# A change to a kernel

A Trainium2 kernel in raw Bass. Each change is traced through the code before it is run; then its result is given, and at the end why.

## The inputs

From the reference program:

~~~python
D_MODEL = 1024
BATCH = 1
SEQ = 1024
DEPTH = 2
N_A_LAYERS = DEPTH // 2
N_B_LAYERS = DEPTH - N_A_LAYERS
CONV_WIDTH = 31
N_HEADS = 8
HEAD_DIM = D_MODEL // N_HEADS // 2
V_DIM = 2 * HEAD_DIM
QK_WIDTH = N_HEADS * 2 * HEAD_DIM
V_WIDTH = N_HEADS * V_DIM
D_FF = -(-(8 * D_MODEL) // (3 * 256)) * 256
Q_BLOCK = 128
EPS = 1e-6
kernel_name = "yoco_conformer_diffattn_alibi"
_drawn_inputs = setup_inputs
def setup_inputs(seed: int = 0) -> dict:
    key = jax.random.key(seed)
    ks = iter(jax.random.split(key, 32))
    f32 = jnp.float32
    def nrm(shape, scale):
        return jax.random.normal(next(ks), shape, f32) * scale
    def gain(shape):
        return 1.0 + nrm(shape, 0.02)
    D = D_MODEL
    return {
        "x": nrm((BATCH, SEQ, D), 1.0),
        "conv_norm_g": gain((N_A_LAYERS, D)),
        "pw1_w": nrm((N_A_LAYERS, D, 2 * D), D ** -0.5),
        "pw1_b": nrm((N_A_LAYERS, 2 * D), 0.02),
        "dw_w": nrm((N_A_LAYERS, CONV_WIDTH, D), CONV_WIDTH ** -0.5),
        "dw_b": nrm((N_A_LAYERS, D), 0.02),
        "conv_ln_g": gain((N_A_LAYERS, D)),
        "conv_ln_b": nrm((N_A_LAYERS, D), 0.02),
        "pw2_w": nrm((N_A_LAYERS, D, D), D ** -0.5),
        "pw2_b": nrm((N_A_LAYERS, D), 0.02),
        "kv_norm_g": gain((D,)),
        "w_k": nrm((D, QK_WIDTH), D ** -0.5),
        "w_v": nrm((D, V_WIDTH), D ** -0.5),
        "attn_norm_g": gain((N_B_LAYERS, D)),
        "w_q": nrm((N_B_LAYERS, D, QK_WIDTH), D ** -0.5),
        "lambda_q1": nrm((N_B_LAYERS, HEAD_DIM), 0.1),
        "lambda_k1": nrm((N_B_LAYERS, HEAD_DIM), 0.1),
        "lambda_q2": nrm((N_B_LAYERS, HEAD_DIM), 0.1),
        "lambda_k2": nrm((N_B_LAYERS, HEAD_DIM), 0.1),
        "subln_g": gain((N_B_LAYERS, V_DIM)),
        "w_o": nrm((N_B_LAYERS, V_WIDTH, D), V_WIDTH ** -0.5),
        "ffn_norm_g": gain((DEPTH, D)),
        "ffn_w1": nrm((DEPTH, D, D_FF), D ** -0.5),
        "ffn_w3": nrm((DEPTH, D, D_FF), D ** -0.5),
        "ffn_w2": nrm((DEPTH, D_FF, D), D_FF ** -0.5),
        "final_norm_g": gain((D,)),
    }
def setup_inputs(seed=0):
    import zlib
    import numpy as np
    out = dict(_drawn_inputs(seed))
    spreads = {}
    factors = {'conv_norm_g': 3.462,
     'pw1_b': 2.898,
     'conv_ln_g': 2.968,
     'conv_ln_b': 3.198,
     'kv_norm_g': 4.477,
     'attn_norm_g': 6.401,
     'lambda_k2': 4.003,
     'subln_g': 6.205,
     'ffn_norm_g': 2.88,
     'final_norm_g': 2.812}
    for name, (base, spread) in spreads.items():
        noise = np.random.default_rng([zlib.crc32(name.encode()), seed]).standard_normal(out[name].shape)
        drawn = base * np.exp(spread * noise) if base else spread * noise
        out[name] = __import__('jax').numpy.asarray(drawn.astype(out[name].dtype))
    for name, factor in factors.items():
        out[name] = (out[name] * factor).astype(out[name].dtype)
    return out
~~~

## The kernel

This version passes the check below. Parts that the changes do not touch are left out, as marked.

~~~python
import math
from contextlib import ExitStack
from dataclasses import dataclass
import concourse.bass as bass
from concourse import mybir
F32 = mybir.dt.float32
F32R = mybir.dt.float32r
F16 = mybir.dt.float16
ALU = mybir.AluOpType
ACT = mybir.ActivationFunctionType
AX_X = mybir.AxisListType.X
P = 128
D = 1024
T = 1024
HT = 512
KC = D // P
TB = T // P
F = 2816
FC = F // P
CW = 31
# ... lines 21 to 29 left out
LA, LB = 0, 1
# ... lines 31 to 75 left out
AGAIN = PW2A + KC
# ... lines 77 to 89 left out
HC = KC // 2
# ... lines 91 to 98 left out
DOWN_BANKS = ((2, 3, 6, 7), (4, 5, 0, 1))
def each(*adds):
    return [(n, *add) for n in range(HC) for add in adds]
DOWN_ADDS = (each(("sum", (0, 0))), each(("product", (0, 0))),
# ... lines 103 to 107 left out
HIDDEN_SUM = {D_22: T_4, D_S3: T_3, D_S2: T_2, D_S1: T_1}
# ... lines 109 to 111 left out
DRING = 6
# ... lines 113 to 115 left out
def ring_load(d):
    p, k = divmod(d, PAIRS)
    return list(RINGED).index(p) * PAIRS + k
LOAD_STEPS = [d for d in range(STEPS_D) if d // PAIRS != D_S3]
LOAD_SEMS = 8
def loads_through(d):
    g = LOAD_STEPS.index(d)
    return sum(2 if e // PAIRS == D_S2 else 1 for e in LOAD_STEPS[g % LOAD_SEMS:g + 1:LOAD_SEMS])
# ... lines 124 to 126 left out
def weight_sums(d):
    p, k = divmod(d, PAIRS)
    return sum(n * PAIRS for q, n in SUMS_OF.items() if q < p) + SUMS_OF[p] * (k + 1)
def adds_through(p, n=None):
    before = sum(len(a) for a in DOWN_ADDS[:p])
    if n is None:
        return before + len(DOWN_ADDS[p])
    return before + max(i for i, (m, what, _) in enumerate(DOWN_ADDS[p]) if m == n and what == "product") + 1
def ubank(q):
    return UBANKS[q % len(UBANKS)]
def slot(b):
    return (b if b < AGAIN else b + 2) % RING
def slot_before(b):
    return b - {AGAIN: 2, AGAIN + 1: 2, AGAIN + 2: 6, AGAIN + 3: 6}.get(b, RING)
def uslot(q):
    return (q + 2 * slot(TAIL)) % USLOTS
def down_slot(d):
    return uslot(ALL_PRODUCTS + d)
def turn_bank(i):
    return (4, 0, 4, 0, 4, 0, 2, 6)[i]
# ... lines 147 to 152 stand in the diff
    [(n, LB) for n in range(LATE, KC)] + [(BEHIND, LB)]
CONV_V, CONV_G = (0, 1, 3, 5, 7), (2, 4, 6)
IN_BANKS = CONV_V[2:]
LOW_AT = {(0, 16): 4, (0, 24): 5, (1, 16): 6, (1, 24): 7, (3, 16): 10, (3, 21): 11, (5, 2): 14, (5, 7): 15}
GLU_AT = {(0, 8): (0, LB), (0, 28): (1, LA), (1, 8): (1, LB), (1, 20): (2, LA), (3, 14): (3, LB), (3, 30): (4, LA),
          (5, 13): (6, LA), (5, 28): (7, LA), (7, 13): (6, LB)}
TAP_BUFS = 4
def tap_slot(m, i):
    return (m * (CW - 2) + i - 2) % TAP_BUFS
def results_through(b):
    if b < PW2A:
        return 2 * pair(b // 2, LA if b // 2 == BEHIND else LB) + b % 2 + 1
    if b < F0A.block0:
        return 4 * KC - 2 + b - PW2A + 1
    if b < PW2B:
        return F0A.result0 + b - F0A.block0 + 1
# ... lines 169 to 176 left out
def square(v, k, hf=0):
    return v * KC + k if v < SUM_F1 else v * KC + 2 * k + hf
def sums_through(v, j):
    return sum(SUM_MATMULS[:v]) + j + 1
def squares_added(v, k, hf=0):
    return ADDED_UP.index(v) * (KC - 1) + (k if v < SUM_F1 else 2 * k - 1 + hf)
# ... lines 183 to 187 left out
TAPS0 = 16
VEC_BEHIND = 3
LAST_X = 3 * P
CONV_OPS = CW + 1
# ... lines 192 to 199 left out
LAST = HEADS - 1
ORDER = [(0, 2, 1, 3, 4, 5)] + [(0, 1, 2, 3, 4, 5)] * (HEADS - 2) + [(0, 2, 4, 1, 3, 5)]
RESULTS = [(n, LA) for n in range(4)] + [(n, LB) for n in range(4)] + [(n, hf) for n in range(4, KC) for hf in (LA, LB)]
STORED = HEADS - 2
# ... lines 204 to 234 left out
    for part in range(4):
# ... lines 236 to 247 left out
    for k, hf in OPERAND_AT.get((h, i), ()):
# ... lines 249 to 257 left out
def plan():
    bank, before, idle, holder = {}, {}, [0, 1, 6], {0: None, 1: None, 6: None}
# ... lines 260 to 277 left out
KB = 1024
X_AT = 0
S_AT = 32 * KB
G_AT = S_AT + 64 * KB
RAW_AT = G_AT + 48 * KB
W_AT = RAW_AT + 8 * KB
RSTD_AT = W_AT + 32 * KB
# ... lines 285 to 287 left out
def trunk(nc, a, out):
    with ExitStack() as ctx:
# ... lines 290 to 296 left out
        Sh = at("Sh", [P, 2, KC, HT], F32R, S_AT)
        Sl = at("Sl", [P, 2, KC, HT], F32R, S_AT + 32 * KB)
# ... lines 299 to 308 left out
        cvA = at("cvA", [P, KC, HT], F32, G_AT + 17 * KB)
# ... lines 310 to 320 left out
        cg = at("cg", [P, HT], F32, G_AT + 37 * KB)
        tap = at("tap", [P, TAP_BUFS, HT], F32, G_AT + 39 * KB)
        cacc = at("cacc", [P, HT], F32, RSTD_AT + 2 * KB)
# ... lines 324 to 332 left out
        p1, q6, u4, va = (at(n, [P, HT], F32, R_AT + (8 + 2 * i) * KB)[:, :]
                          for i, n in enumerate(("p1", "q6", "u4", "va")))
# ... lines 335 to 338 left out
        g_dram = nc.dram_tensor("g_dram", (FC, 2, P, HT), F32, kind="Internal").ap()
        t_dram = nc.dram_tensor("t_dram", (4, PAIRS, P, HT), F32, kind="Internal").ap()
# ... lines 341 to 353 left out
        ob = at("ob", [P, HT], F32, G_AT + 44 * KB)
        ojunk = at("ojunk", [P, 4, P], F32, G_AT + 46 * KB)
        raw = [at(f"raw{r}", [P, KC, P], F32, RAW_AT + r * 4 * KB) for r in range(2)]
        usum = at("usum", [P, HC, HT], F32, R_AT + 8 * KB)
# ... lines 358 to 363 stand in the diff
        sc1 = at("sc1", [P, T], F32, R_AT + 14 * KB)
        qS = at("qS", [P, T], F32, W_AT + 16 * KB)
        kS = at("kS", [P, T], F32, W_AT + 20 * KB)
        oback = at("oback", [P, 2, KC, HT], F32, S_AT + 32 * KB)
# ... lines 368 to 387 left out
        ps = nc.alloc_psum_tensor("ps", [P, 8, HT], F32)
        def col(name, k=0):
            return vec[:, bass.ds(VECS[name][0] + k, 1)]
        def added_up(v):
            return cacc if v in (SUM_LN_A, SUM_LN_B) else mu
# ... lines 393 to 433 left out
        conv_s = sem("conv_s")
        p_ok = sem("p_ok")
        cg_s = sem("cg_s")
        cg_ok = sem("cg_ok")
        cv_ok = sem("cv_ok")
# ... lines 439 to 562 left out
        def _(sp):
# ... lines 564 to 566 left out
            for n, (name, (at0, rows)) in enumerate(VECS.items()):
                src = a[name]
# ... lines 569 to 655 left out
            def hidden_load(d):
# ... lines 657 to 665 left out
                if p in HIDDEN_SUM:
                    sp.wait_ge(t_out[HIDDEN_SUM[p]], 16 * (u // 2 + 1))
                    src = t_dram[HIDDEN_SUM[p], k]
                else:
# ... lines 670 to 674 left out
                    src = g_dram[c, hf]
# ... lines 676 to 683 left out
            def second_layer():
# ... lines 685 to 687 left out
                for i in range(len(blocks)):
                    if i + 4 < len(blocks):
                        _, what, c, b = blocks[i + 4]
# ... lines 691 to 786 left out
        def _(pool):
# ... lines 788 to 794 left out
            def att_passed(h, r):
                if h >= HEADS:
                    return
                b = att_block(h, r)
                pool.wait_ge(raw_in[b % 2], 16 * (b // 2 + 1))
# ... lines 800 to 814 stand in the diff
            pool.wait_ge(s_lo, OP_F0B * KC)
            bt = bias[:, :]
            pool.iota(sc1[:, :], pattern=[[1, T]], base=-(T - P), channel_multiplier=-1,
                      allow_small_or_imprecise_dtypes=True).then_inc(bias_ok, 1)
            pool.wait_ge(bias_ok, 1)
            pool.tensor_scalar(bt, sc1[:, :], Q_SHIFT / QK_SCALE, 0.0, ALU.mult, ALU.add).then_inc(bias_ok, 1)
            def head_bias(h):
# ... lines 822 to 824 left out
                pool.tensor_scalar(bt, bt, 0.5, 0.0, ALU.mult, ALU.add).then_inc(bias_ok, 1)
                pool.wait_ge(bias_ok, 2 * h + 3)
                pool.affine_select(out=bias[:, T - P:T], in_=bias[:, T - P:T], compare_op=ALU.is_ge, fill=MASKED,
# ... lines 828 to 840 left out
        def _(act):
            def squares(v, n, src, ready, value, hf=0):
# ... lines 843 to 845 left out
                if v in ADDED_UP:
                    dst = buf[:, (j - 1) % 2 if v < SUM_F1 else j % 2, :]
                    if n == 0:
                        dst = added_up(v)[:, :] if v < SUM_F1 else acc1[:, hf, :]
# ... lines 850 to 853 left out
                else:
                    dst = buf[:, j % 2, :]
                    if j >= 2:
                        act.wait_ge(sum_mm, sums_through(v, j - 2))
                act.activation(dst if len(src.shape) == 2 else by_block(dst), src, ACT.Square).then_inc(sq_ok, 1)
            def root(n, hf, v, j=0, bank=5):
                act.wait_ge(sum_mm, sums_through(v, j))
                act.activation(rstd[:, hf, :], ps[:, bank, :], ACT.Sqrt, bias=eps, scale=1.0 / D).then_inc(std_ok, 1)
            def hi(b):
# ... lines 863 to 874 left out
                act.activation(flat(ring_hi(b)), flat(raw[b % 2][:, 0:n, :]), ACT.Copy).then_inc(w_hi, 1)
            act.wait_ge(consts, 4)
            act.activation(spare, eps, ACT.Sqrt)
            for t in range(TB):
# ... lines 879 to 882 left out
                act.activation(xrs[:, t:t + 1], xss[:, t:t + 1], ACT.Sqrt, bias=eps, scale=1.0 / D).then_inc(xsd_ok, 1)
                if t == 3:
                    hi(0)
                    act.wait_ge(vec_ev, 3)
                    for k in range(KC):
                        act.wait_ge(xn_t, k + 1)
                        act.activation(Sh[:, LA, k, :], ps[:, k, :], ACT.Copy,
                                       scale=col("conv_norm_g", k)).then_inc(s_hi, 1)
                    hi(1)
            for k in range(KC):
                act.wait_ge(xn_t, KC + k + 1)
                act.activation(Sh[:, LB, k, :], ps[:, 4 + k % 4, :], ACT.Copy,
                               scale=col("conv_norm_g", k)).then_inc(s_hi, 1)
            def x_copies(q0):
                for q in range(q0, q0 + 4):
                    act.wait_ge(xr_t, q + 1)
                    act.activation(X(q % KC, q // KC), by_block(ps[:, 4 + q % 4, :]), ACT.Copy).then_inc(xr_ev, 1)
            def gate(n, hf):
                act.wait_ge(mm, 2 * pair(n, hf) + 1)
                q = pair(n, hf)
                if n:
                    act.wait_ge(u_ok, q - 1)
                act.activation(tmp[:, q % 2, :], ps[:, 2 * (q % 2), :], ACT.Sigmoid,
                               bias=col("pw1_b", KC + n)).then_inc(sig_ok, 1)
            def pad(n):
# ... lines 908 to 931 stand in the diff
            gate(0, LB)
            pad(0)
            hi(4)
# ... lines 935 to 940 left out
            x_copies(4)
            pad(1)
            hi(6)
# ... lines 944 to 983 stand in the diff
            def ln_square(hf, n):
                squares(SUM_LN_B if hf else SUM_LN_A, n, (cvB if hf else cvA)[:, n, :], xc_ok, KC * hf + n + 1)
            def ln_split(hf, n):
                c = (cvB if hf else cvA)[:, n, :]
                act.wait_ge(ln_t, KC * hf + n + 1)
                act.activation(c, c, ACT.Silu, bias=col("conv_ln_b", n), scale=col("conv_ln_g", n)).then_inc(ln_y, 1)
# ... lines 990 to 992 left out
                act.activation(Sh[:, LA, n, :], c, ACT.Copy).then_inc(s_hi, 1)
# ... lines 994 to 1007 left out
            hi(AGAIN + 1)
# ... lines 1009 to 1011 left out
            for n in range(KC):
                act.wait_ge(fx_ok, n + 1)
                act.activation(Sh[:, LA, n, :], tmp[:, n % 4, :], ACT.Copy, scale=col("ffn_norm_g", n)).then_inc(s_hi, 1)
# ... lines 1015 to 1018 left out
            act.activation(sq[:, 0, :], ps[:, 6, :], ACT.Sigmoid, bias=col("pw1_b", KC + BEHIND)).then_inc(sig_ok, 1)
            def ffn(f, beside):
                for i, (g, what, c, b) in enumerate(f.order()):
# ... lines 1022 to 1026 left out
                    for j, hf in enumerate(f.halves):
# ... lines 1028 to 1038 left out
                        elif what == "w3" and f is not F1:
                            act.wait_ge(g_ok, h + 1)
                            act.activation(G0h[:, c, :], tmp[:, 2 + c % 2, :], ACT.Copy).then_inc(hid_hi, 1)
# ... lines 1042 to 1053 left out
            for n in range(KC):
                hi(PW2B + n + 2)
                act.wait_ge(x_ok, KC + n + 1)
                act.activation(by_block(Sh[:, LB, n, :]), X(n, LB), ACT.Copy,
                               scale=col("ffn_norm_g", n)).then_inc(s_hi, 1)
                squares(SUM_F0B, n, X(n, LB), x_ok, KC + n + 1)
            root(3, LB, SUM_F0B)
            def att_high(hf, n, f):
                act.wait_ge(add_ok, f.last_added(n, 0) + 1)
                act.activation(by_block(Sh[:, hf, n, :]), X(n, hf), ACT.Copy).then_inc(s_hi, 1)
# ... lines 1064 to 1079 left out
            def att_split(h, r):
# ... lines 1081 to 1086 left out
                act.activation(flat(Wh[SLOT[r]]), flat(raw[b % 2]), ACT.Copy).then_inc(w_hi, 1)
            def wo_split(n):
# ... lines 1089 to 1099 left out
                act.activation(flat(Wh[n % 4][:, 0:size, :]), flat(raw[b % 2][:, 0:size, :]), ACT.Copy).then_inc(w_hi, 1)
# ... lines 1101 to 1151 left out
            def row(h, i):
                t, last = TB * h + i, h == LAST
# ... lines 1154 to 1220 left out
            for n in range(KC):
                for hf in F1.halves:
                    act.wait_ge(wo_ev, 2 * KC + 2 * n + hf + 1)
                    act.activation(by_block(Sh[:, hf, n, :]), X(n, hf), ACT.Copy,
                                   scale=col("ffn_norm_g", KC + n)).then_inc(s_hi, 1)
# ... lines 1226 to 1231 left out
            def sum_parts():
                for k in range(HC):
                    for to, hf in ((tv[1], LA), (tv[2], LB)):
                        act.activation(by_block(to[:, k, :]), X(k, hf), ACT.Copy,
                                       scale=col("ffn_norm_g", KC + k)).then_inc(t_e, 1)
# ... lines 1237 to 1240 left out
            def up_high(u, j):
# ... lines 1242 to 1251 left out
                src = {A11: raw[0][:, 0:HC, :], A12: raw[0][:, HC:KC, :], A22: raw[1][:, HC:KC, :],
# ... lines 1253 to 1285 left out
            def y_square(t):
# ... lines 1287 to 1291 left out
                act.activation(xrs[:, t:t + 1], yss[:, t:t + 1], ACT.Sqrt, bias=eps, scale=1.0 / D).then_inc(ysd_ok, 1)
            for d in range(STEPS_D):
# ... lines 1294 to 1304 left out
                act.activation(flat(Uh[down_slot(d)]), flat(down_weights(d)), ACT.Copy).then_inc(dw_hi, 1)
# ... lines 1306 to 1314 left out
                act.activation(Dh[d % GRING][:, :], hidden_chunk(d), ACT.Copy).then_inc(dg_hi, 1)
                if p == D_11 + 1 and 4 <= d % PAIRS < 4 + HC:
# ... lines 1317 to 1320 left out
                    act.activation(usum[:, n, :], ps[:, DOWN_BANKS[0][n], :], ACT.Copy).then_inc(p1_ok, 1)
# ... lines 1322 to 1324 left out
            def y_square_first(t):
# ... lines 1326 to 1330 left out
                act.activation(ybias[:, j:j + 1], yfirst[:, j:j + 1], ACT.Identity, bias=eps,
                               scale=1.0 / D).then_inc(yfirst_ok, 1)
            def y_square_last(t):
# ... lines 1334 to 1339 left out
                act.activation(xrs[:, t:t + 1], yss[:, t:t + 1], ACT.Sqrt, bias=ybias[:, j:j + 1],
                               scale=1.0 / D).then_inc(ysd_ok, 1)
# ... lines 1342 to 1350 left out
        def _(dve):
            def lo(b):
                if b >= BLOCKS:
                    return
                n = down_size(b)
                dve.wait_ge(w_hi, b + 1)
                dve.tensor_tensor(flat(ring_lo(b)), flat(raw[b % 2][:, 0:n, :]), flat(ring_hi(b)).bitcast(F32),
                                  ALU.subtract).then_inc(w_lo, 1)
            def add_square(v, n, hf=0):
# ... lines 1360 to 1363 left out
                dve.tensor_tensor(to, to, buf[:, j % 2, :], ALU.add).then_inc(acc_ok, 1)
            def recip(n, hf):
                dve.wait_ge(std_ok, n + 1)
                dve.reciprocal(rstd[:, hf, :], rstd[:, hf, :]).then_inc(rstd_ok, 1)
            def x_scaled(t):
# ... lines 1369 to 1373 left out
                dve.tensor_scalar(xn[:, t % 4, :], xrow[:, t, :], xrs[:, t:t + 1], None, ALU.mult).then_inc(xn_ok, 1)
            def x_low(hf, k):
                dve.wait_ge(s_hi, KC * hf + k + 1)
                dve.scalar_tensor_tensor(Sl[:, hf, k, :], ps[:, 4 + k % 4 if hf else k, :], col("conv_norm_g", k),
                                         Sh[:, hf, k, :].bitcast(F32), ALU.mult, ALU.subtract).then_inc(s_lo, 1)
# ... lines 1379 to 1385 left out
            lo(0)
            for k in range(KC):
                x_low(LA, k)
            lo(1)
# ... lines 1390 to 1393 left out
            def glu(n, hf):
                q = pair(n, hf)
                dve.wait_ge(mm, 2 * q + 2)
                dve.wait_ge(sig_ok, q + 1)
# ... lines 1398 to 1429 stand in the diff
            dve.tensor_tensor(lpair[:, :, :], lamv[:, 0:4:2, :], lamv[:, 1:4:2, :], ALU.mult).then_inc(lam_s, 1)
            dve.wait_ge(lam_s, 1)
            dve.tensor_reduce(lsum, lpair[:, :, :], AX_X, ALU.add).then_inc(lam_s, 1)
# ... lines 1433 to 1450 stand in the diff
                        dve.wait_ge(lam_s, 4)
                        dve.tensor_scalar(neg_lam, neg_lam, -LAMBDA_INIT, None, ALU.add).then_inc(lam_s, 1)
                    if (n, i) in LOW_AT:
# ... lines 1454 to 1460 stand in the diff
            def ln_scale(hf, n):
                c = (cvB if hf else cvA)[:, n, :]
                dve.wait_ge(xc_ok, KC * hf + n + 1)
                dve.tensor_tensor(c, c, rstd[:, hf, :], ALU.mult).then_inc(ln_t, 1)
            def ln_low(hf, n):
                dve.wait_ge(s_hi, ((OP_LN_B if hf else OP_LN_A)) * KC + n + 1)
# ... lines 1467 to 1474 stand in the diff
                    add_square(SUM_LN_A, n - 1)
            add_square(SUM_LN_A, KC - 1)
            glu(KC - 1, LB)
            recip(0, LA)
# ... lines 1479 to 1481 left out
            for n in range(KC):
                ln_low(LA, n)
                if n in (4, 6):
                    lo(PW2A + n // 2 - 2)
            def pw2_out(hf, n):
                r = (F0A.result0 - 2 if hf == LA else F0B.result0) - KC + n
                dve.wait_ge(mm, r + 1)
                dve.scalar_tensor_tensor(X(n, hf), by_block(ps[:, n % 4, :]), col("pw2_b", n), X(n, hf),
                                         ALU.add, ALU.add).then_inc(x_ok, 1)
            for n in range(KC):
                if n < KC - 2:
                    lo(PW2A + n + 2)
# ... lines 1494 to 1496 left out
                if n == KC - 2:
                    lo(AGAIN)
            add_square(SUM_F0A, KC - 1)
            lo(AGAIN + 1)
            lo(F0A.block0)
            recip(1, LA)
            dve.wait_ge(rstd_ok, 2)
            for n in range(KC + 2):
                if n < KC:
                    if n >= 4:
                        dve.wait_ge(s_lo, OP_F0A * KC + n - 3)
                    dve.tensor_tensor(by_block(tmp[:, n % 4, :]), X(n, LA), by_block(rstd[:, LA, :]),
                                      ALU.mult).then_inc(fx_ok, 1)
                if n >= 2:
                    m = n - 2
                    dve.wait_ge(s_hi, OP_F0A * KC + m + 1)
                    dve.scalar_tensor_tensor(Sl[:, LA, m, :], tmp[:, m % 4, :], col("ffn_norm_g", m),
                                             Sh[:, LA, m, :].bitcast(F32), ALU.mult, ALU.subtract).then_inc(s_lo, 1)
                if n == 5:
                    lo(F0A.block0 + 1)
            def glu_behind():
                dve.wait_ge(mm, F0A.result0)
                dve.wait_ge(sig_ok, pair(BEHIND, LB) + 1)
                dve.scalar_tensor_tensor(upB[:, BEHIND, PAD:UP], ps[:, 7, :], col("pw1_b", BEHIND), sq[:, 0, :],
                                         ALU.add, ALU.mult).then_inc(u_ok, 1)
            def ffn(f, beside):
# ... lines 1523 to 1528 left out
                for i, (g, what, c, b) in enumerate(f.order()):
# ... lines 1530 to 1538 left out
                    for j, hf in enumerate(f.halves):
# ... lines 1540 to 1544 left out
                        if what == "w1" and not f.scaled:
                            dve.wait_ge(mm, f.result0 + r + 1)
                            if f is F1 and c:
                                dve.wait_ge(g_ok, h - 1)
                            dve.tensor_tensor(plain, ps[:, bank, :], rstd[:, hf, :], ALU.mult).then_inc(t1_ok, 1)
                        elif what == "w3" and f.scaled:
                            dve.wait_ge(mm, f.result0 + r + 1)
                            dve.wait_ge(silu_ok, h + 1)
                            dve.tensor_tensor(gated, ps[:, bank, :], plain, ALU.mult).then_inc(g_ok, 1)
                            left = g, c
                        elif what == "w3":
                            t = f.plain(g, c, j)
                            dve.wait_ge(mm, f.result0 + r + 1)
                            if f is F1 and c:
                                dve.wait_ge(g_st[hf], 16 * c)
                            dve.tensor_tensor(gated, ps[:, bank, :], rstd[:, hf, :], ALU.mult).then_inc(t3_ok, 1)
                            dve.wait_ge(t3_ok, t + 1)
                            dve.wait_ge(silu_ok, h + 1)
                            dve.tensor_tensor(gated, gated, plain, ALU.mult).then_inc(g_ok, 1)
                            if f is not F1:
                                left = g, c
                        elif what == "w2":
                            dve.wait_ge(mm, f.result0 + r + 1)
                            dve.tensor_tensor(X(c, hf), by_block(ps[:, bank, :]), X(c, hf), ALU.add).then_inc(add_ok, 1)
            def beside_f0a(i):
                if i == 0:
                    glu_behind()
                for s in range(STEPS * i, min(STEPS * (i + 1), KC * CONV_OPS)):
# ... lines 1573 to 1579 stand in the diff
                if SUM_AT <= i < SUM_AT + 4:
                    for n in range(max(2 * (i - SUM_AT), 1), 2 * (i - SUM_AT) + 2):
                        add_square(SUM_LN_B, n)
                if i == ROOT_AT:
# ... lines 1584 to 1592 left out
            def operand_low(op, hf, n, gain=None):
                dve.wait_ge(s_hi, op + 1)
                dve.scalar_tensor_tensor(by_block(Sl[:, hf, n, :]), X(n, hf), 1.0 if gain is None else gain,
                                         by_block(Sh[:, hf, n, :].bitcast(F32)), ALU.mult, ALU.subtract).then_inc(s_lo, 1)
            for n in range(KC):
                lo(PW2B + n + 2)
                pw2_out(LB, n)
                if n:
                    operand_low(OP_F0B * KC + n - 1, LB, n - 1, col("ffn_norm_g", n - 1))
# ... lines 1602 to 1604 left out
            operand_low(OP_F0B * KC + KC - 1, LB, KC - 1, col("ffn_norm_g", KC - 1))
# ... lines 1606 to 1631 left out
            def projected(h, m):
# ... lines 1633 to 1636 left out
                if m < 2:
                    dve.scalar_tensor_tensor(qS[:, cs], ps[:, BANK["p", h, m], :], Q_SHIFT, rstd[:, m % 2, :],
                                             ALU.mult, ALU.mult).then_inc(pj_ev, 1)
                else:
                    dve.tensor_tensor((kS, vS)[m // 2 - 1][:, cs], ps[:, BANK["p", h, m], :], rstd[:, m % 2, :],
                                      ALU.mult).then_inc(pj_ev, 1)
            def qk_low(h, hf):
                cs = slice(hf * HT, (hf + 1) * HT)
                for n, (lo, hi, st) in enumerate(((Ql, Qh, qS), (Kl, Kh, kS))):
                    dve.wait_ge(qk_hi, 4 * h + 2 * hf + n + 1)
                    dve.tensor_tensor(lo[:, cs], st[:, cs], hi[:, cs].bitcast(F32), ALU.subtract).then_inc(qk_lo, 1)
            def score_rows(t, c):
# ... lines 1649 to 1655 left out
                dve.tensor_tensor_reduce(sc1[:, 0:w] if c else sc0[:, t % 2, 0:w],
                                         flat(ps[:, 2 + 2 * c:4 + 2 * c, :])[:, 0:w], bias[:, b0:b0 + w],
                                         -QK_SCALE / Q_SHIFT, 3e38, ALU.add, ALU.min, negmax[:, m:m + 1]).then_inc(s_ev, 1)
            def att_weights(t):
# ... lines 1660 to 1666 left out
                dve.tensor_scalar(rlam, rowsum[:, m:m + 1], rr[:, 1:2], neg_lam, ALU.mult, ALU.mult).then_inc(att_s, 1)
                dve.wait_ge(att_s, 2 * t + 2)
                dve.scalar_tensor_tensor(p0, sc1[:, 0:w], rlam, p0, ALU.mult, ALU.add).then_inc(a_ok, 1)
# ... lines 1670 to 1683 left out
            def out_norm(h, i0, i1, turn):
# ... lines 1685 to 1688 left out
                dve.tensor_tensor(oss(h, i0, i1), oss(h, i0, i1), first_shares(h, i0, i1),
                                  ALU.mult).then_inc(orec_ok, 1)
                dve.wait_ge(orec_ok, 2 * turn + 2)
                dve.tensor_tensor(o, o, oss(h, i0, i1).unsqueeze(2).to_broadcast([P, i1 - i0, P]),
                                  ALU.mult).then_inc(o_ev, 1)
            def operand_low_part(k, hf):
                dve.wait_ge(o_hi, OPERAND_TURN[k, hf] + 1)
                dve.scalar_tensor_tensor(Sl[:, hf, k, :], ps[:, BANK["b", k, hf], :], sub_g,
                                         Sh[:, hf, k, :].bitcast(F32), ALU.mult, ALU.subtract).then_inc(o_lo, 1)
# ... lines 1698 to 1711 left out
            def row(h, i):
                t, last = TB * h + i, h == LAST
# ... lines 1714 to 1814 left out
            def up_low(u, j):
                q = PRODUCTS * u + j
                r = uslot(q)
                src = {A11: raw[0][:, 0:HC, :], A12: raw[0][:, HC:KC, :], A22: raw[1][:, HC:KC, :],
# ... lines 1819 to 1899 left out
            def down_sums(d):
# ... lines 1901 to 1905 left out
                w, one, two = draw[n % DRING][:, :, :], dkeep[0][k][:, :, :], dkeep[1][k][:, :, :]
# ... lines 1907 to 1961 left out
            def down_adds(p, i0, i1):
                done = adds_through(p - 1) if p else 0
                for i in range(i0, min(i1, len(DOWN_ADDS[p]))):
                    n, what, to = DOWN_ADDS[p][i]
# ... lines 1966 to 1969 left out
                    if done + i >= HC:
                        dve.wait_ge(dx_ok, done + i - HC + 1)
                    src = ps[:, DOWN_BANKS[p % 2][n], :] if what == "product" else usum[:, n, :]
                    if to == "sum":
                        dve.tensor_tensor(usum[:, n, :], src, usum[:, n, :], ALU.add).then_inc(dx_ok, 1)
                    else:
                        x = X(HC * to[0] + n, to[1])
                        dve.tensor_tensor(x, by_block(src), x, ALU.add).then_inc(dx_ok, 1)
            def y_row(t):
# ... lines 1979 to 1982 left out
                dve.scalar_tensor_tensor(yout[t][:, :], flat(ps[:, b0:b0 + 2, :]), xrs[:, t:t + 1],
                                         grow[:, :], ALU.mult, ALU.mult).then_inc(y_ok, 1)
# ... lines 1985 to 2004 left out
        def _(pe):
# ... lines 2006 to 2025 left out
            def dense(b, bank, src_h, src_l, chunks, free, value, ready=None):
                s = slot(b)
                pe.wait_ge(w_lo, b + 1)
                pe.wait_ge(free, value)
                for k in range(chunks):
                    if ready is not None:
                        ready(k)
                    ins = product(ps[:, bank, :], Wh[s][:, k, :], Wl[s][:, k, :], src_h[:, k, :], src_l[:, k, :],
                                  k == 0, k == chunks - 1)
                ins.then_inc(mm, 1)
# ... lines 2036 to 2042 left out
            def pw1_results(n, hf):
                ready = s_ready(hf * KC) if n == 0 else None
                for what in range(2):
                    if n == 0:
                        free, value = s_lo, KC * hf + 1 + what
                    else:
                        free, value = (u_ok if what else sig_ok), pair(n, hf) - 1
                    dense(gate_block(n) + what, 2 * (pair(n, hf) % 2) + what, Sh[:, hf], Sl[:, hf], KC, free, value, ready)
                    ready = None
                    yield what
            def x_raw(q0):
                for q in range(q0, q0 + 4):
                    hf, k = q // KC, q % KC
                    if q < 4:
                        pe.wait_ge(s_lo, 2 * KC)
                    else:
                        pe.wait_ge(xr_ev, q - 3)
                    for t in range(4):
# ... lines 2061 to 2070 stand in the diff
                          stop=n == KC - 1).then_inc(mean_mm, 1)
            def sum_up(v, hf=0, bank=5):
                pe.wait_ge(acc_ok, squares_added(v, KC - 1, hf))
                if v:
# ... lines 2075 to 2090 left out
            for n in range(1, LATE):
                for hf in (LA, LB):
                    if (n, hf) != (BEHIND, LB):
                        pw1_pair(n, hf)
                    if n < 3:
# ... lines 2096 to 2105 stand in the diff
            for n in range(KC):
                free, value = (u_ok, pair(LATE if n // 2 else KC - 1, LB) + 1) if n < 4 else (x_ok, n - 3)
                dense(PW2A + n, n % 4, Sh[:, LA], Sl[:, LA], KC, free, value, s_ready(OP_LN_A * KC) if n == 0 else None)
            def sum_beside(k):
# ... lines 2110 to 2116 stand in the diff
                    return first(r)
                r -= ring
                for g, what, c, b in f.order():
                    j = r - (b - f.block0) * f.nh
                    if 0 <= j < f.nh:
                        if what == "w1":
                            return (silu_ok, f.hidden(g, c, j) + 1) if f.scaled else (t1_ok, f.plain(g, c, j) + 1)
                        if what == "w3":
                            return (g_ok, f.hidden(g, c, j) + 1) if f.scaled else (t3_ok, f.plain(g, c, j) + 1)
                        return add_ok, f.added(g, c, j) + 1
            def both(f, op, first, i, g, what, c, b):
# ... lines 2128 to 2133 left out
                for k in range(chunks):
                    for m in range(3):
                        for j in f.halves:
                            if m == 0 and i == 0:
                                pe.wait_ge(s_lo, op * KC + f.nh * k + j + 1)
                            h, l = Sh[:, j, k, :], Sl[:, j, k, :]
# ... lines 2140 to 2143 left out
            def ffn(f, op, first, beside):
                for i, (g, what, c, b) in enumerate(f.order()):
# ... lines 2146 to 2256 left out
            def operand_turn(k, hf):
# ... lines 2258 to 2263 left out
                for j in range(4):
                    src = oback[:, hf, k, j * P:(j + 1) * P] if k < STORED else orow[:, 4 * hf + j, :]
# ... lines 2266 to 2455 left out
~~~

## The check

Each version is built for the chip and then run in the instruction-level simulator with its race detector on. The run must end, and the outputs must be finite and agree with the reference within bounds. A version can fail by a data race, a semaphore race, a deadlock, NaN or inf, wrong values, a read of memory that it has not written, or a refusal by the build. The simulator fills memory that was never written with NaN and refuses most reads of bytes that still belong to an earlier tile.

## Change 1, to the kernel above

~~~diff
--- before.py
+++ after.py
@@ -147,6 +147,26 @@
 Y_BLOCKS = (4, 5, 6, 7, 0, 1, 2, 3)
 LATE = KC - 2
 BEHIND = LATE - 1
+def pair(n, hf):
+    return PAIRS1.index((n, hf))
+PAIRS1 = [(n, hf) for n in range(BEHIND) for hf in (LA, LB)] + [(n, LA) for n in range(BEHIND, KC)] + \
+    [(n, LB) for n in range(LATE, KC)] + [(BEHIND, LB)]
+SHARE = (0, 0, 17, 11, 13, 11, 12, 11)
+SHARED = tuple(n for n in range(KC) if SHARE[n])
+TAP_BUFS = 4
+LOW_AT = {(0, 16): 4, (0, 24): 5, (1, 16): 6, (1, 24): 7, (3, 15): 10, (3, 18): 11, (4, 16): 12, (4, 18): 13,
+          (5, 2): 14, (5, 5): 15}
+GLU_AT = {(0, 8): (0, LB), (0, 28): (1, LA), (1, 8): (1, LB), (1, 20): (2, LA), (2, 13): (3, LA), (3, 12): (3, LB),
+          (4, 13): (4, LB), (5, 11): (6, LA), (6, 6): (7, LA), (7, 4): (6, LB)}
+JOIN_AT = {(3, 4): 2, (6, 3): 5, (7, 3): 6}
+def shared_before(n):
+    return sum(SHARE[:n])
+def tap_slot(n, i):
+    return (shared_before(n) - 2 * SHARED.index(n) + i - 2) % TAP_BUFS
+def on_vector(hf, n):
+    return CW if hf else CW - SHARE[n]
+def vector_before(hf, n):
+    return sum(on_vector(0, m) + (1 if SHARE[m] else 0) for m in range(KC if hf else n)) + (CW * n if hf else 0)
 def pair(n, hf):
     return PAIRS1.index((n, hf))
 PAIRS1 = [(n, hf) for n in range(BEHIND) for hf in (LA, LB)] + [(n, LA) for n in range(BEHIND, KC)] + \
@@ -358,6 +378,7 @@
         Wh = [at(f"Wh{r}", [P, KC, P], F32R, W_AT + r * 8 * KB) for r in range(RING)]
         Wl = [at(f"Wl{r}", [P, KC, P], F32R, W_AT + r * 8 * KB + 4 * KB) for r in range(RING)]
         rstd = at("rstd", [P, 2, HT], F32, RSTD_AT)
+        parts = (rstd[:, 0, :], cacc[:, :])
         vS = at("vS", [P, T], F32, R_AT)
         bias = at("bias", [P, T], F16, R_AT + 4 * KB)
         sc0 = at("sc0", [P, 2, T], F32, R_AT + 6 * KB)
@@ -800,15 +821,16 @@
                 at0 = VECS["attn_norm_g" if r == Q_R else "kv_norm_g"][0]
                 g = vec[:, at0:at0 + KC].unsqueeze(2).to_broadcast([P, KC, P])
                 pool.tensor_tensor(raw[b % 2][:, :, :], raw[b % 2][:, :, :], g, ALU.mult).then_inc(raw_ok, 1)
-            for m, n in enumerate(CONV_G):
+            for m, n in enumerate(SHARED):
                 o = cvA[:, n, :]
-                for i in range(2, CW):
+                done = shared_before(n) - 2 * m
+                for i in range(2, SHARE[n]):
                     dst = cg[:, :] if i % 2 else o
-                    pool.wait_ge(p_ok, m * CW + i + 1)
+                    pool.wait_ge(p_ok, shared_before(n) + i + 1)
                     if i >= 4:
-                        pool.wait_ge(cg_s, m * (CW - 2) + i - 3)
-                    pool.tensor_tensor(dst, dst, tap[:, tap_slot(m, i), :], ALU.add).then_inc(cg_s, 1)
-                pool.wait_ge(cg_s, (m + 1) * (CW - 2))
+                        pool.wait_ge(cg_s, done + i - 3)
+                    pool.tensor_tensor(dst, dst, tap[:, tap_slot(n, i), :], ALU.add).then_inc(cg_s, 1)
+                pool.wait_ge(cg_s, done + SHARE[n] - 2)
                 pool.tensor_tensor(o, o, cg[:, :], ALU.add).then_inc(cg_ok, 1)
             att_passed(0, Q_R)
             att_passed(0, K_R)
@@ -908,24 +930,21 @@
                 act.wait_ge(u_ok, pair(n, LA) + 1)
                 act.activation(upB[:, n, 0:PAD], upA[:, n, HT:UP], ACT.Copy).then_inc(pad_ok, 1)
             def taps(n, i0, i1):
-                m = CONV_G.index(n)
+                m = SHARED.index(n)
                 for i in range(i0, i1):
-                    j = i // 2 + (TAPS0 if i % 2 else 0)
+                    j = CW - SHARE[n] + i
                     wj = dw[:, j * KC + n:j * KC + n + 1]
                     src = upA[:, n, j:j + HT]
                     if i == 0:
                         act.wait_ge(u_ok, pair(n, LA) + 1)
                         act.wait_ge(zero_ok, 1)
-                        act.activation(cvA[:, n, :], src, ACT.Identity, bias=col("dw_b", n), scale=wj).then_inc(p_ok, 1)
-                    elif i == 1:
-                        if m:
-                            act.wait_ge(cg_ok, m)
-                        act.activation(cg[:, :], src, ACT.Copy, scale=wj).then_inc(p_ok, 1)
-                    else:
-                        k = m * (CW - 2) + i - 2
-                        if k >= TAP_BUFS:
-                            act.wait_ge(cg_s, k - TAP_BUFS + 1)
-                        act.activation(tap[:, tap_slot(m, i), :], src, ACT.Copy, scale=wj).then_inc(p_ok, 1)
+                    if i == 1 and m:
+                        act.wait_ge(cg_ok, m)
+                    k = shared_before(n) - 2 * m + i - 2
+                    if i >= 2 and k >= TAP_BUFS:
+                        act.wait_ge(cg_s, k - TAP_BUFS + 1)
+                    dst = tap[:, tap_slot(n, i), :] if i >= 2 else (cg[:, :] if i else cvA[:, n, :])
+                    act.activation(dst, src, ACT.Copy, scale=wj).then_inc(p_ok, 1)
             hi(2)
             gate(0, LA)
             hi(3)
@@ -944,40 +963,42 @@
             gate(2, LA)
             x_copies(8)
             hi(7)
-            taps(2, 0, 10)
+            taps(2, 0, 8)
             gate(2, LB)
             x_copies(12)
             pad(2)
             hi(8)
             hi(9)
-            taps(2, 10, 19)
+            taps(2, 8, SHARE[2])
             gate(3, LA)
-            taps(2, 19, CW)
+            taps(3, 0, 6)
             gate(3, LB)
             pad(3)
             hi(10)
             hi(11)
+            taps(3, 6, SHARE[3])
             gate(4, LA)
             pad(4)
-            taps(4, 0, 9)
+            taps(4, 0, 7)
             gate(4, LB)
             hi(12)
             hi(13)
-            taps(4, 9, 18)
+            taps(4, 7, SHARE[4])
             gate(5, LA)
             hi(14)
             hi(15)
             pad(5)
-            taps(4, 18, 27)
+            taps(5, 0, 7)
             gate(6, LA)
             pad(6)
-            taps(4, 27, CW)
-            taps(6, 0, 6)
+            taps(5, 7, SHARE[5])
+            taps(6, 0, 4)
             gate(7, LA)
             pad(7)
-            taps(6, 6, 15)
+            taps(6, 4, SHARE[6])
+            taps(7, 0, 3)
             gate(6, LB)
-            taps(6, 15, CW)
+            taps(7, 3, SHARE[7])
             def mean(hf):
                 act.wait_ge(mean_mm, KC * (hf + 1))
                 act.activation(mu[:, :], ps[:, 4, :], ACT.Copy, scale=1.0 / D).then_inc(mu_ok, 1)
@@ -1398,32 +1419,43 @@
                 dve.scalar_tensor_tensor((upB if hf else upA)[:, n, PAD:UP], ps[:, 2 * (q % 2) + 1, :], col("pw1_b", n),
                                          tmp[:, q % 2, :], ALU.add, ALU.mult).then_inc(u_ok, 1)
             def conv(hf, n, i):
-                m = n if hf else CONV_V.index(n)
                 up, o = (upB, cvB[:, n, :]) if hf else (upA, cvA[:, n, :])
-                two = (ps[:, 6, :], ps[:, 7, :]) if hf == LA and n in IN_BANKS else (o, cacc[:, :])
-                before = (len(CONV_V) * hf + m) * CW
-                if i == CW:
-                    dve.wait_ge(conv_s, before + CW)
-                    dve.tensor_tensor(o, o, two[1], ALU.add).then_inc(cv_ok, 1)
+                w, before = on_vector(hf, n), vector_before(hf, n)
+                shared = not hf and SHARE[n]
+                part = parts[n % 2]
+                two = (ps[:, 6, :], ps[:, 7, :]) if shared else (o, cacc[:, :])
+                if i == w:
+                    dve.wait_ge(conv_s, before + w)
+                    if shared:
+                        dve.tensor_tensor(part, part, ps[:, 7, :], ALU.add).then_inc(conv_s, 1)
+                    else:
+                        dve.tensor_tensor(o, o, cacc[:, :], ALU.add).then_inc(cv_ok, 1)
                     return
                 dst = two[i % 2]
-                j = i // 2 + (TAPS0 if i % 2 else 0)
+                j = i // 2 + (-(-w // 2) if i % 2 else 0)
                 wj = dw[:, j * KC + n:j * KC + n + 1]
                 src = up[:, n, j:j + HT]
                 if i == 0:
                     dve.wait_ge(u_ok, 2 * KC if hf else pair(n, LA) + 1)
                     dve.wait_ge(pad_ok if hf else zero_ok, n + 1 if hf else 1)
-                if i < 2 and (hf or m):
-                    dve.wait_ge(cv_ok, len(CONV_V) * hf + m)
-                if i == 0:
-                    if two[0] is not o:
+                    if shared:
                         dve.wait_ge(xr_ev, 2 * KC)
+                    dve.wait_ge(conv_s, before)
                     dve.tensor_scalar(dst, src, wj, col("dw_b", n), ALU.mult, ALU.add).then_inc(conv_s, 1)
                 elif i == 1:
+                    if hf or n == 1:
+                        dve.wait_ge(cv_ok, KC * hf + n)
                     dve.tensor_scalar(dst, src, wj, None, ALU.mult).then_inc(conv_s, 1)
                 else:
                     dve.wait_ge(conv_s, before + i - 1)
-                    dve.scalar_tensor_tensor(o if i == CW - 1 else dst, src, wj, dst, ALU.mult, ALU.add).then_inc(conv_s, 1)
+                    last = shared and i == (w - 1) // 2 * 2
+                    if last and n >= 4:
+                        dve.wait_ge(cv_ok, n - 1)
+                    dve.scalar_tensor_tensor(part if last else dst, src, wj, dst, ALU.mult, ALU.add).then_inc(conv_s, 1)
+            def join(n):
+                dve.wait_ge(conv_s, vector_before(LA, n + 1))
+                dve.wait_ge(cg_ok, SHARED.index(n) + 1)
+                dve.tensor_tensor(cvA[:, n, :], cvA[:, n, :], parts[n % 2], ALU.add).then_inc(cv_ok, 1)
             lo(2)
             lo(3)
             dve.wait_ge(lam_in, 16 * 4)
@@ -1433,18 +1465,18 @@
             dve.wait_ge(vec_ev, 3)
             dve.tensor_scalar(sub_g, col("subln_g"), 1.0 - LAMBDA_INIT, None, ALU.mult).then_inc(lam_s, 1)
             glu(0, LA)
-            for n in CONV_V:
-                if n == 3:
+            for n in range(KC):
+                if n == 2:
                     glu(2, LB)
                     lo(8)
                     lo(9)
-                    glu(3, LA)
+                if n == 4:
+                    join(3)
+                    glu(4, LA)
                 if n == 5:
-                    glu(4, LB)
-                    lo(12)
-                    lo(13)
+                    join(4)
                     glu(5, LA)
-                for i in range(CONV_OPS):
+                for i in range(on_vector(LA, n) + 1):
                     if (n, i) == (1, 0):
                         dve.wait_ge(lam_e, 1)
                         dve.tensor_tensor(neg_lam, lexp[:, 1:2], lexp[:, 0:1], ALU.subtract).then_inc(lam_s, 1)
@@ -1454,7 +1486,10 @@
                         lo(LOW_AT[n, i])
                     if (n, i) in GLU_AT:
                         glu(*GLU_AT[n, i])
+                    if (n, i) in JOIN_AT:
+                        join(JOIN_AT[n, i])
                     conv(LA, n, i)
+            join(KC - 1)
             def centre(hf, n):
                 c = (cvB if hf else cvA)[:, n, :]
                 dve.tensor_tensor(c, c, mu[:, :], ALU.subtract).then_inc(xc_ok, 1)
@@ -1467,8 +1502,7 @@
                 dve.tensor_tensor(Sl[:, LA, n, :], (cvB if hf else cvA)[:, n, :], Sh[:, LA, n, :].bitcast(F32),
                                   ALU.subtract).then_inc(s_lo, 1)
             dve.wait_ge(mu_ok, 1)
-            dve.wait_ge(cv_ok, len(CONV_V))
-            dve.wait_ge(cg_ok, len(CONV_G))
+            dve.wait_ge(cv_ok, KC)
             for n in range(KC):
                 centre(LA, n)
                 if n >= 2:
@@ -1573,7 +1607,7 @@
                     conv(LB, *divmod(s, CONV_OPS))
                 if i == CENTRE_AT:
                     dve.wait_ge(mu_ok, 2)
-                    dve.wait_ge(cv_ok, len(CONV_V) + KC)
+                    dve.wait_ge(cv_ok, 2 * KC)
                 if CENTRE_AT <= i < CENTRE_AT + 4:
                     for n in range(2 * (i - CENTRE_AT), 2 * (i - CENTRE_AT) + 2):
                         centre(LB, n)
@@ -2061,10 +2095,7 @@
                         ins = transpose(ps[:, 4 + q % 4, t * P:(t + 1) * P], xrow[:, 4 * hf + t, k * P:(k + 1) * P])
                     ins.then_inc(xr_t, 1)
             def mean(hf, n):
-                if hf == LA and n in CONV_G:
-                    pe.wait_ge(cg_ok, CONV_G.index(n) + 1)
-                else:
-                    pe.wait_ge(cv_ok, len(CONV_V) + n + 1 if hf else CONV_V.index(n) + 1)
+                pe.wait_ge(cv_ok, KC * hf + n + 1)
                 if n == 0 and hf == LA:
                     pe.wait_ge(xr_ev, 2 * KC)
                 pe.matmul(ps[:, 4, :], ones[:, :], (cvB if hf else cvA)[:, n, :], start=n == 0,
@@ -2096,10 +2127,10 @@
                         x_raw(8 * (n - 1) + 4 * hf)
             for n in range(LATE, KC):
                 pw1_pair(n, LA)
-            for n in range(4):
+            for n in range(5):
                 mean(LA, n)
             pw1_pair(LATE, LB)
-            for n in range(4, KC):
+            for n in range(5, KC):
                 mean(LA, n)
             pw1_pair(KC - 1, LB)
             sum_up(SUM_LN_A)
@@ -2110,7 +2141,7 @@
                 if k == 4:
                     sum_up(SUM_F0A)
             for what in range(2):
-                dense(AGAIN + what, 6 + what, Sh[:, LB], Sl[:, LB], KC, cv_ok, len(CONV_V), None if what else sum_beside)
+                dense(AGAIN + what, 6 + what, Sh[:, LB], Sl[:, LB], KC, cv_ok, KC, None if what else sum_beside)
             def freed(f, r, first):
                 ring = 6 if f.nh == 2 else 4
                 if r < ring:
~~~

### Trace

1. The hunks, in order.
- Constants: 20 lines enter after `BEHIND = LATE - 1`: `pair`, `PAIRS1`, `SHARE`, `SHARED`, `TAP_BUFS`, `LOW_AT`, `GLU_AT`, `JOIN_AT`, `shared_before`, `tap_slot(n, i)`, `on_vector`, `vector_before`.
- `parts = (rstd[:, 0, :], cacc[:, :])`: two SBUF partial sums.
- Pool: walks `SHARED`; waits on `p_ok`, increments `cg_s` and `cg_ok`.
- ACT `taps`: tap index `CW - SHARE[n] + i`, all Copy; `p_ok`.
- ACT schedule: new `taps` ranges.
- DVE `conv`: split by `on_vector`; PSUM banks 6 and 7 for shared channels; new `join` increments `cv_ok`.
- DVE schedule: `for n in range(KC)`, with some explicit `glu` and `lo` calls moved.
- The centre waits, PE `mean`, the mean split at 5, and the AGAIN wait: `cv_ok` alone.

2. The constants hunk. Its header is `@@ -147,6 +147,26 @@`, with three context lines before and three after and no minus line. The trailing context is the kernel's own `def pair(n, hf):` and `PAIRS1 = ...`. In the kernel, `CONV_V, CONV_G = ...`, `IN_BANKS`, `LOW_AT = {(0, 16): 4, ...}`, `GLU_AT = {(0, 8): (0, LB), ...}`, `TAP_BUFS = 4` and `def tap_slot(m, i)` follow directly. Does a later hunk remove them? The next header is `@@ -358,6 +378,7 @@`, an offset of exactly 20, so nothing between was removed. Python runs the module from top to bottom, so the old `LOW_AT`, `GLU_AT` and `tap_slot` rebind the new ones. `JOIN_AT`, `SHARE`, `SHARED`, `on_vector` and `vector_before` have no later namesake among the printed lines, and they stay new.

3. Which tables are then in force?
- `GLU_AT`: (0,8)->(0,LB), (0,28)->(1,LA), (1,8)->(1,LB), (1,20)->(2,LA), (3,14)->(3,LB), (3,30)->(4,LA), (5,13)->(6,LA), (5,28)->(7,LA), (7,13)->(6,LB).
- The new entry `(2, 13): (3, LA)` is gone.
- `tap_slot(n, i)` computes (29n + i - 2) % 4, which is (n + i - 2) % 4.

4. Does the old slot formula let ACT overwrite a live tap? In channel 2 (m = 0), k = i - 2 and the slot is i % 4. Four consecutive k use four different slots, and `act.wait_ge(cg_s, k - TAP_BUFS + 1)` frees the same slot's earlier user. At a channel border the phase can shift. There `if i == 1 and m: act.wait_ge(cg_ok, m)` comes before the first i >= 2. `cg_ok` comes from Pool's final add, which waits `cg_s >= done + SHARE[n] - 2`, so all earlier taps have been read. The slot question closes.

5. Pool and ACT counts. `SHARE` sums to 75. ACT's ranges for channel 2 are 0..8 and 8..17; for channel 3, 0..6 and 6..11; for channel 4, 0..7 and 7..13; for channel 5, 0..7 and 7..11; for channel 6, 0..4 and 4..12; for channel 7, 0..3 and 3..11. Each channel is covered once and in order, so Pool's `p_ok >= shared_before(n) + i + 1` matches. At i = 2 of channel 2, `p_ok >= 3` covers the writes of `cvA`, `cg` and the tap.

6. DVE channels 0 and 1: w = 31 and `-(-w // 2)` = 16, which equals `TAPS0`. `vector_before(LA, 1)` = 31 and `vector_before(LA, 2)` = 62. `cacc` is reused in channel 1 at i = 1 after `cv_ok >= 1`. The last even op, i = 30, writes `o`. At i = 31 `conv_s >= before + 31` gates the add, then `cv_ok` rises. These are sound.

7. DVE channel 2: w = 31 - 17 = 14, so i runs 0..14. Before it come `glu(2, LB)`, `lo(8)` and `lo(9)`. ACT's `hi(8)` and `hi(9)` follow `x_copies(12)`, so `xr_ev >= 16` is also reachable. At i = 12, `(w - 1) // 2 * 2` = 12, so the result goes to `parts[0]`. At i = 13 it goes to bank 7. At i = 14 the wait is `conv_s >= 76`, and the add into `part` brings `conv_s` to 77. At most one PSUM input per instruction is used, which is legal on VectorE. Whether `rstd[:, 0, :]` shares bytes with something live here lies in omitted lines.

8. Who issues `glu(3, LA)`? The diff deletes the explicit `glu(3, LA)` from the old `if n == 3:` block. The new `if n == 2:` block holds `glu(2, LB)`, `lo(8)` and `lo(9)` only. The replacement was meant to be the new table's `(2, 13)`, which is overwritten (step 3). During n = 2 no key (2, i) exists in the live `GLU_AT`, and `JOIN_AT` has none either. The glus issued by the end of n = 2 are (0,LA), (0,LB), (1,LA), (1,LB), (2,LA) and (2,LB): six increments of `u_ok`.

9. DVE enters n = 3 at i = 0. `LOW_AT` starts at (3,16), `GLU_AT` at (3,14) and `JOIN_AT` at (3,4), so nothing comes before `conv(LA, 3, 0)`. That call runs `dve.wait_ge(u_ok, 2 * KC if hf else pair(n, LA) + 1)`. `PAIRS1` begins (0,LA), (0,LB), (1,LA), (1,LB), (2,LA), (2,LB), (3,LA), so pair(3, LA) = 6 and the wait is `u_ok >= 7`.

10. Can anything else raise `u_ok` to 7? The printed increments of `u_ok` are in `glu` and `glu_behind`, both on DVE. `glu_behind` is called from `beside_f0a(0)`, far later on the same queue. ScalarE and Pool only wait on it: `act.wait_ge(u_ok, pair(n, LA) + 1)` in `taps(3, 0, 6)` needs the same 7. The Trainium skill's PSUM page gives VectorE a strict FIFO queue, so DVE cannot pass its own wait. DVE stays at 6 for ever.

11. The other engines. ACT passes `gate(3, LA)` (mm 13, `u_ok >= 5`) and stops in `taps(3, 0, 6)` at i = 0. Pool finishes channel 2 and then waits for `p_ok >= 18`. PE stalls once it needs a further `u_ok` or `sig_ok`, or weights whose `lo` is unissued.

12. Remaining places, briefly. `lo(12)`, `lo(13)` and `glu(4, LB)` were also dropped from the explicit blocks and exist only in the overwritten tables, so later waits would also have no producer. `cv_ok` totals 8 for LA (channels 0 and 1, then six joins), which matches `dve.wait_ge(cv_ok, KC)`. Those waits are never reached.

13. Weighing. The stop in step 9 is certain on every schedule, because the missing increment is absent from the program itself. Before it, the `tap` ring, `cg`, `cacc` and banks 6 and 7 are ordered by the waits shown. An alias of `rstd[:, 0, :]` is only a possibility in omitted lines. The forecast is a hang, with VectorE waiting for `u_ok >= 7` before the convolution of channel 3.

Verdict before the run: it deadlocks (chance of passing: 2 in 100).

### Result

The version deadlocked.

~~~text
DeadlockException: Deadlock detected!
simulate(): machine quiescent with 42 timeline(s) still parked — deadlock:
  core 0 I-11028: parked on SemWait { wait: SyncWait { sync_type: semaphore, id: 136, ant_name: Some("u_ok"), wait_mode: sem_ge_imm, wait_value: Some(7), wait_reg: None }, receive_overhead_ns: 29 }
  core 0 I-11045: pa
~~~

## Trying a fix

Steps 2, 8 and 9 found the parked wait `u_ok` >= 7: the old tables rebind the new ones, so `glu(3, LA)` is never issued. Only removing the later rebindings also restores `glu(4, LB)`, `lo(12)`, `lo(13)` and `tap_slot(n, i)`. The cut second line is not needed.

~~~diff
--- before.py
+++ after.py
@@ -174,10 +174,4 @@
 CONV_V, CONV_G = (0, 1, 3, 5, 7), (2, 4, 6)
 IN_BANKS = CONV_V[2:]
-LOW_AT = {(0, 16): 4, (0, 24): 5, (1, 16): 6, (1, 24): 7, (3, 16): 10, (3, 21): 11, (5, 2): 14, (5, 7): 15}
-GLU_AT = {(0, 8): (0, LB), (0, 28): (1, LA), (1, 8): (1, LB), (1, 20): (2, LA), (3, 14): (3, LB), (3, 30): (4, LA),
-          (5, 13): (6, LA), (5, 28): (7, LA), (7, 13): (6, LB)}
-TAP_BUFS = 4
-def tap_slot(m, i):
-    return (m * (CW - 2) + i - 2) % TAP_BUFS
 def results_through(b):
     if b < PW2A:
~~~

The seventh `u_ok` increment now comes at (2, 13), before channel 3. The new tables issue every pair in `PAIRS1` order and blocks 4 to 15 in order, each key below its channel's operation count, and the eight `cv_ok` increments match the waits. The new risk is a race the hang hid: channel 3 writes `cacc` with no direct wait for channel 1's add, and left-out lines may alias `rstd`. Later `conv_s` waits on the same queue make that unlikely. Chance of passing: 86 in 100.

The patched version passed the check.

The pass confirms that with the new tables in force the run ends with values in bounds; the patched version was not run on a chip. The patch cures the fault and gives nothing up. `CONV_V`, `CONV_G`, `IN_BANKS` and the second `pair` and `PAIRS1` stay. "Only removing" is false: placing the new tables after the old ones works too. "The new tables issue every pair" is also false: `glu(2, LB)` and `lo(8)`, among others, are explicit calls.

## Why change 1 failed

The rule comes from the code: a wait for at least a count ends only if enough increments can be reached without first passing that wait. Before the change the explicit `glu(3, LA)`, ahead of channel 3's convolution, gave it. A chip would be harmed too (not run): the Trainium skill's PSUM page makes the VectorE queue strict FIFO, and its page on debugging hangs lists unsatisfiable semaphore waits as a cause.

The trace in hindsight. The forecast before the run was right, by the true cause; steps 2, 8 and 9 decided it and hold.

Step 11 is false in "waits for `p_ok >= 18`". Pool's loop starts at i = 2, so channel 3 first waits for 17 + 2 + 1 = 20, with `p_ok` at 17.

Step 10 is false in "ScalarE and Pool only wait on it". The printed Pool lines never touch `u_ok`; PE does, through `free, value = (u_ok if what else sig_ok)`.

Step 12's missing producers are real, and the patched version restores them. Step 12 missed `lo(11)` at (3, 21) and `glu(7, LA)` at (5, 28), out of reach since those loops end at i = 20. Step 7's doubt about bytes shared with `rstd` rested on left-out lines; the patched version keeps that buffer and passed in the simulator.

To carry over. When a change inserts module-level tables that replace old ones of the same name, check that the old definitions are deleted or stand before the new ones, then recount each semaphore's increments from the binding that is last, above all where explicit calls were moved into a table.
